# A change to a kernel

A Trainium2 kernel in raw Bass. Each change is traced through the code before it is run; then its result is given, and at the end why.

## The inputs

From the reference program:

~~~python
D_MODEL = 1024
BATCH = 1
SEQ = 256
DEPTH = 2
HEAD_DIM = 64
ROPE_DIM = HEAD_DIM // 4
ROPE_THETA = 500000.0
N_FOX_HEADS = 8
N_DSA_HEADS = 8
N_MOBA_HEADS = D_MODEL // HEAD_DIM
DSA_KV_RANK = 128
DSA_NOPE_DIM = HEAD_DIM - ROPE_DIM
DSA_V_DIM = HEAD_DIM
N_IDX_HEADS = 4
IDX_DIM = 64
DSA_TOPK_MAX = 256
MOBA_BLOCK = 256
MOBA_TOPB_MAX = 3
D_FF = 2816
CONV_WIDTH = 3
Q_BLOCK = 128
MOBA_Q_CHUNK = 16
EPS = 1e-6
N_EVEN = (DEPTH + 1) // 2
N_ODD = DEPTH // 2
FOX_WIDTH = N_FOX_HEADS * HEAD_DIM
DSA_WIDTH = N_DSA_HEADS * HEAD_DIM
EVEN_SIZES = (FOX_WIDTH, FOX_WIDTH, FOX_WIDTH, N_FOX_HEADS, DSA_WIDTH, DSA_KV_RANK, ROPE_DIM,
              N_IDX_HEADS * IDX_DIM, IDX_DIM, N_IDX_HEADS)
EVEN_IN_DIM = sum(EVEN_SIZES)
ODD_IN_DIM = 3 * N_MOBA_HEADS * HEAD_DIM
DEPTH_2 = 1
CHUNK = 64
QBLK = 128
P_DIM = 256
MLA_HEADS = 8
Q_LORA = 256
KV_LORA = 128
NOPE_D = 64
ROPE_D = 32
V_D = 64
ROPE_THETA_2 = 10000.0
ML_HEADS = 4
ML_HD = 128
ML_W = ML_HEADS * ML_HD
CONV_K = 4
def setup_inputs(seed=0):
    out = dict(first_inputs(seed))
    for name, value in second_inputs(seed + 1).items():
        if name != "x":
            out[name + "_2"] = value
    return out
def setup_inputs(seed=0):
    import zlib
    import numpy as np
    out = dict(_drawn_inputs(seed))
    spreads = {}
    factors = {'g_ckv': 4.686,
     'conv_b': 3.63,
     'q_norm_g_2': 3.416,
     'kv_norm_g_2': 2.883,
     'b_igate_2': 200.0,
     'b_router_group_2': 38.053,
     'b_router_expert_2': 15.023,
     'norm_ple_g_2': 68.219,
     'conv_b_2': 4.767,
     'mh_norm_g_2': 3.902,
     'ml_skip_2': 6.017,
     'norm_ffn_g_2': 3.465}
    for name, (base, spread) in spreads.items():
        noise = np.random.default_rng([zlib.crc32(name.encode()), seed]).standard_normal(out[name].shape)
        drawn = base * np.exp(spread * noise) if base else spread * noise
        out[name] = __import__('jax').numpy.asarray(drawn.astype(out[name].dtype))
    for name, factor in factors.items():
        out[name] = (out[name] * factor).astype(out[name].dtype)
    return out
~~~

## The kernel

This version passes the check below. Parts that the changes do not touch are left out, as marked.

~~~python
from contextlib import ExitStack
from itertools import chain
import numpy as np
import concourse.bass as bass
from concourse import mybir
ALU = mybir.AluOpType
ACT = mybir.ActivationFunctionType
F32 = mybir.dt.float32
F32R = mybir.dt.float32r
I32 = mybir.dt.int32
AX = mybir.AxisListType.X
P = 128
S = 256
DM = 1024
# ... lines 15 to 17 left out
C_ID, C_U, C_ONE = 0, 128, 256
# ... lines 19 to 22 left out
C_W = 1276
CAP = 64
NU = 7
NX = 5
UW = 2048
# ... lines 28 to 47 left out
        self.sem, self.n = sem, 0
    def inc(self, ins):
        self.n += 1
        ins.then_inc(self.sem, 1)
        return self.n
# ... lines 53 to 58 left out
    def wait_ge(self, sem, value):
        if self.seen.get(sem.name, 0) < value:
            self.seen[sem.name] = value
            self.e.wait_ge(sem, value)
class Count:
    def __init__(self, sem):
        self.sem, self.n, self.at = sem, 0, {}
    def inc(self, ins, *name):
        self.n += 1
        self.at[name] = self.n
        ins.then_inc(self.sem, 1)
def build(nc, A, out):
    with ExitStack() as ctx:
        def sb(name, shape, dt=F32):
            return ctx.enter_context(nc.sbuf_tensor(name, shape, dt))
        def sem(name):
            return ctx.enter_context(nc.semaphore(name))
        bank = [ctx.enter_context(nc.psum_tensor(f"ps{i}", [P, 512], F32)) for i in range(8)]
        full = [sem(f"full{i}") for i in range(8)]
        drained = [sem(f"drained{i}") for i in range(8)]
        ring = sb("ring", [P, NU, UW])
        loaded = [sem(f"loaded{i}") for i in range(NU + NX)]
        x = sb("x", [P, 2, DM])
        xs = sb("xs", [P, 2, DM])
        mix = xs
        cst = sb("cst", [P, C_W])
# ... lines 85 to 91 left out
        gfin = sb("gfin", [P, 2, DM])
# ... lines 93 to 101 left out
        st = sb("st", [P, 64])
        rin = sb("rin", [P, 16])
# ... lines 104 to 115 left out
        ppT = sb("ppT", [P, 2, 256])
# ... lines 117 to 120 left out
        def opened(*shapes):
            room = ExitStack()
            stages[0] += 1
            return [room] + [room.enter_context(nc.sbuf_tensor(f"{n}_{stages[0]}", sh, dt)) for n, sh, dt in shapes]
        HH = (("hh", [P, 8, S], F32R), ("hl", [P, 8, S], F32R))
        QK = (("qT", [P, 8, S], F32), ("kT", [P, 8, S], F32))
        MH = (("mh", [P, 8, S], F32R), ("ml", [P, 8, S], F32R))
        W2 = (("wh", [P, 3, 1024], F32R), ("wl", [P, 3, 1024], F32R))
        PR = (("smb", [P, 3, 384], F32), ("pb", [P, 3, 384], F32), ("ptb", [P, 3, 384], F32))
        BIG = ("big", [P, 2, 3072], F32)
        SA = ("sA", [P, 2, 2048], F32)
        MBS = ("mb", [P, 2112], F32)
        wroom, wh, wl = opened(*W2)
        r1, big1, sA1, mb1, smb1, pb1, ptb1, tops = opened(BIG, SA, MBS, *PR, ("top", [P, 768], F32))
# ... lines 135 to 139 left out
        FF = (("ffh", [P, 22, S], F32R), ("ffl", [P, 22, S], F32R), ("ft", [P, 2, S], F32), ("gq", [P, 2, S], F32))
        r1, hhf, hlf, ffh, ffl, ft, gq = opened(*HH, *FF)
        r1.close()
        r1, big2, sA2, smb2, pb2, ptb2, qT2, kT2 = opened(BIG, ("sA", [P, 2, 1024], F32), *PR, *QK)
# ... lines 144 to 148 left out
        r1, big3, sA3, mb3, smb3, pb3, ptb3 = opened(("big", [P, 6656], F32), SA, MBS, *PR)
# ... lines 150 to 153 left out
        r1.close()
        wroom.close()
        r1, S_, xg, ringx, ScT, ysh, ysl, xh, xl, smr, wsl, rsl = opened(
            ("S_", [P, 2, 2, 512], F32R), ("xg", [P, 2, 8, S], F32), ("ringx", [P, NX, UW], F32), ("ScT", [P, 4, S], F32R),
            ("ysh", [P, 2, DM], F32R), ("ysl", [P, 2, DM], F32R), ("xh", [P, 2, DM], F32R), ("xl", [P, 2, DM], F32R),
# ... lines 159 to 166 stand in the diff
            units.append((name, parts))
            return len(units) - 1
        def cols_of(W, n0, width):
            return [unit(None, (lambda v: v[:, 0:4 * width].rearrange("p (k n) -> p k n", k=4),
                                W[c * 512:(c + 1) * 512, n0:n0 + width].rearrange("(k p) n -> p k n", p=P)))
# ... lines 172 to 205 left out
        c_in2 = [split_of([unit(None, (lambda v: v[:, 0:1696].rearrange("p (k n) -> p k n", k=4)[:, :, 0:416],
# ... lines 207 to 211 left out
                 split_of([unit(None, *[((lambda v, j=j: v.rearrange("p (m k n) -> p m k n", m=2, k=8)[:, j]),
                                         W[:, 928 + (2 * i + j) * P:928 + (2 * i + j + 1) * P]
                                         .rearrange("(k p) n -> p k n", p=P)) for j in range(2)]) for i in range(2)], 1024)]
        u_uq = unit("uq", (lambda v: v[:, 0:1536].rearrange("p (k n) -> p k n", k=2),
                           A["w_uq_2"][0].rearrange("(k p) n -> p k n", p=P)))
        u_ukv = unit("ukv", (lambda v: v[:, 0:1024], A["w_ukv_2"][0]))
# ... lines 218 to 223 stand in the diff
                    (lambda v: v[:, 0:288].rearrange("p (k n) -> p k n", k=8)[:, :, 0:32],
                     A["w_router_expert_2"][0].rearrange("(k p) n -> p k n", p=P)))
        u_gu, u_dn = {}, {}
        for i in range(16):
            for c in range(2):
                for e_ in (2 * i, 2 * i + 1):
                    u_gu[c, e_] = unit(("gu", c, e_), *[
                        ((lambda v, g=g: v[:, g * 1024:(g + 1) * 1024].rearrange("p (k n) -> p k n", k=4)),
                         A[nm][0, e_].rearrange("(p k) n -> p k n", k=8)[:, 4 * c:4 * c + 4, :])
                        for g, nm in enumerate(("w_gate_e_2", "w_up_e_2"))])
# ... lines 234 to 241 stand in the diff
        order = list(range(NU))
# ... lines 243 to 249 stand in the diff
            before[u] = in_slot[k]
            in_slot[k] = u
            landed[k] += 16 * len(parts)
            place[u] = (k, landed[k])
        def unit_in(q, u):
            k, v = place[u]
# ... lines 256 to 262 stand in the diff
        s_y0, s_y1, s_silr = sem("y0_ready"), sem("y1_ready"), sem("silu_scaled")
        s_cvd = sem("conv_dve")
        s_xn = sem("x_normed")
# ... lines 266 to 279 left out
        s_sg, s_sgm = sem("gate_sig"), sem("gate_mul")
        own_d, own_a, own_p = Own(sem("dve_own")), Own(sem("act_own")), Own(sem("pool_own"))
        later, col = [], {}
        def small(dst, src):
            later.append((dst, src))
# ... lines 285 to 312 left out
        small(bff[:, :], A["b_fox_f"][0].partition_broadcast(P))
        n_early = len(later)
        small(pp[:, :, :], A["p_2"][0, 0].rearrange("(t p) d -> p t d", p=P))
        small(brt[:, 32:36], A["b_router_group_2"][0].partition_broadcast(P))
        small(brt[:, 0:32], A["b_router_expert_2"][0].partition_broadcast(P))
        small(gnf[:, :], A["norm_ffn_g_2"][0].rearrange("(p k) -> p k", k=8))
# ... lines 319 to 325 stand in the diff
            tile, r = col[name]
            return cv[:, tile, r + i:r + i + 1]
        turns, use = [0] * 8, {}
        rot = [0]
        def filled(q, *name):
            b, n = use[name]
            q.wait_ge(full[b], n + 1)
            return bank[b]
        def emptied(q, *name):
            b, n = use[name]
            q.wait_ge(drained[b], n + 1)
        def of(sems, *name):
            return sems[use[name][0]]
        prj = big1[:, :, 0:2524]
        dq = prj[:, :, 1544:2056].rearrange("p t (h d) -> p t h d", d=64)
        ckn = sA1[:, 0, 0:256].rearrange("p (t r) -> p t r", t=2)
# ... lines 342 to 394 left out
        tot = scr[:, 616:648]
        flag = scr[:, 650:651].bitcast(I32)
# ... lines 397 to 404 stand in the diff
            return rin[:, rcol[name] + t:rcol[name] + t + 1]
        head_at = {h if h < 8 else h + 2: h for h in range(16)}
# ... lines 407 to 411 left out
        SP = {g: g + 1 for g in range(32)}
        SP.update({g: 33 + h for h, g in enumerate(G["mla"])})
        z_steps = (0, 2, 4, 6, 8, 9, 10, 11)
        def tensor(e):
            q = Waits(e)
            used = Count(w_used)
            def claim(b, *name):
                n = turns[b]
                turns[b] += 1
                use[name] = (b, n)
                if n:
                    q.wait_ge(drained[b], n)
                return bank[b]
# ... lines 425 to 428 left out
            def mm(o, l, r, start, stop):
                return e.matmul(o, l, r, start=start, stop=stop)
# ... lines 431 to 442 left out
            def norm_T(name, ready):
                for i in range(4):
                    for t in range(2):
                        ready(t, i // 2)
                    b = claim(i, name, i) if name in ("fn0", "fn1") else take(name, i)
                    for j in range(4):
                        k, t = 2 * i + j // 2, j % 2
                        w = tr(b[:, j * P:(j + 1) * P], x[:, t, k * P:(k + 1) * P])
                    w.then_inc(of(full, name, i), 1)
            def added(*name):
                return lambda t, n: emptied(q, *name, t, n)
# ... lines 454 to 458 left out
            def weights(c, h_, l_, n=None):
                q.wait_ge(w_split, c + 1)
                width = chunks[c][2]
                return [v[:, c % 3, 0:width].rearrange("p (k n) -> p k n", k=n) if n else v[:, c % 3, 0:width]
                        for v in (h_, l_)]
            def tok_steps(name, norm, c0, width, hh, hl, h2, l2, banks2):
                for c in range(4):
                    wh_, wl_ = weights(c0 + c, h2, l2, 2)
                    emptied(q, norm, c)
                    for kc in range(2):
                        k = 2 * c + kc
                        for t in range(2):
                            tk = slice(t * P, (t + 1) * P)
# ... lines 472 to 485 left out
            def gemm_tok(*args, after=None):
                for i, _ in enumerate(tok_steps(*args)):
                    if i % 2 and after:
                        after()
            def gemm_fm(name, norm, c0, hh, hl, h2, l2, banks4, after=None):
                for c in range(4):
                    wh_, wl_ = weights(c0 + c, h2, l2, 2)
# ... lines 493 to 510 left out
            def out_steps(name, c0, ks, K, xh_, xl_, ready):
                for k in ks:
                    wh_, wl_ = weights(c0 + k, wh, wl)
                    ready(k)
                    for t in range(2):
                        tk = slice(t * P, (t + 1) * P)
# ... lines 517 to 537 left out
            def probs_T(g, pb):
                if g in SP:
                    q.wait_ge(s_p, SP[g])
# ... lines 541 to 569 left out
            def cumsum(name, v, n):
# ... lines 571 to 573 left out
                mm(b[:, n:2 * n], cst[:, C_U:C_U + P], v[:, 1, :], False, True).then_inc(of(full, name), 1)
            pvd = Count(s_pv)
            def side0():
# ... lines 577 to 633 left out
                q.wait_ge(s_cl, CLATE)
# ... lines 635 to 662 left out
            half = [slice(64 * (h % 2), 64 * (h % 2) + 64) for h in range(8)]
# ... lines 664 to 863 left out
            def z_pieces():
                for m in range(4):
                    wh_, wl_ = weights(c_in2[2] + m, wh, wl, 8)
# ... lines 867 to 925 left out
            for _ in out_steps((2, "out"), c_outm, range(4, 8), 8, mh3, ml3, lambda k: q.wait_ge(s_mls, k // 2 - 1)):
                pass
            norm_T("nf2", added((2, "out")))
            ur = unit_in(q, u_ur)[:, 0:288].rearrange("p (k n) -> p k n", k=8)
            b = take("route")
            for t in range(2):
                for k in range(8):
                    if t == 0 and k % 2 == 0:
                        emptied(q, "nf2", k // 2)
# ... lines 935 to 940 stand in the diff
            mm(b[:, 32:64], cst[:, C_ONE:C_ONE + P], msk[:, 0, :], True, False)
            mm(b[:, 32:64], cst[:, C_U:C_U + P], msk[:, 1, :], False, True)
            mm(b[:, 64:96], cst[:, C_ONE:C_ONE + P], msk[:, 0, :], True, False)
            mm(b[:, 64:96], cst[:, C_ONE:C_ONE + P], msk[:, 1, :], False, True).then_inc(of(full, "rank"), 1)
# ... lines 945 to 954 left out
            def slot_rows(g):
# ... lines 956 to 966 left out
                w.then_inc(of(full, "wsl", g), 1)
            def gate_up(i):
                b = take("gu", i)
                for k in range(8):
                    if k % 2 == 0:
                        emptied(q, "xg", i // 2, k // 2)
                    for h, e_ in enumerate((2 * i, 2 * i + 1)):
# ... lines 974 to 979 left out
                        if k == 3:
                            gu.inc(w, i, h)
                            unit_done[u] = (gu.sem, gu.n)
                        if k == 7 and h == 0:
                            gu.inc(w, i, h, 1)
                            unit_done[u] = (gu.sem, gu.n)
# ... lines 986 to 1010 left out
            def scatter(i):
                emptied(q, "ScT", i // 2)
                for n in range(2):
                    emptied(q, "dn", i, n)
                    for t in range(2):
# ... lines 1016 to 1019 left out
                        if i == 15:
                            w.then_inc(of(full, "moe", t, n), 1)
# ... lines 1022 to 1026 left out
            for i in range(16):
# ... lines 1028 to 1034 left out
                act_T(i)
                if i >= 1:
                    scatter(i - 1)
# ... lines 1038 to 1054 stand in the diff
            def act(o, i, f, **kw):
                return e.activation(o, i, f, **kw)
            def copy(o, i):
                return e.activation(o, i, ACT.Copy)
            def split_hi(upto, h2):
                while hi[0] < upto:
                    c = hi[0]
                    u, half, n, _ = chunks[c]
                    src = unit_in(q, u)[:, half * n:(half + 1) * n]
                    if c >= 3:
                        q.wait_ge(*chunk_done[c - 3])
                    copy(h2[:, c % 3, 0:n], src).then_inc(w_hi, 1)
                    hi[0] += 1
            def evac(o, *name, rows=P, cols=512):
                b = filled(q, *name)
                copy(o, b[0:rows, 0:cols]).then_inc(of(drained, *name), 1)
            def warm():
                act(st[:, 62:63], cst[:, C_ONE:C_ONE + 1], ACT.Sqrt)
            def roots(name, n, rows, junk):
                for i, v in enumerate(rows):
                    act(junk[:, i, :], v, ACT.Square, accum_out=st[:, i:i + 1]).then_inc(s_sq, 1)
                q.wait_ge(s_var, RV[name])
                act(st[:, 16:16 + n], st[:, 8:8 + n], ACT.Sqrt).then_inc(s_std, 1)
            def norm_T(name, hh, c0=None, h2=None):
                if c0 is not None:
                    split_hi(c0 + 1, h2)
                emptied(q, *(("cv0",) if name == "an0" else ("cv", 0)))
                for i in range(4):
                    if c0 is None and i % 2 == 0:
                        continue
                    b = filled(q, name, i)
                    for j in range(2):
                        k = 2 * i + j
                        w = act(hh[:, k, :], b[:, j * S:(j + 1) * S], ACT.Copy,
                                scale=gmid[:, k:k + 1] if name == "nm2" else gain(name, k))
                        if c0 is not None:
                            w.then_inc(s_hh, 1)
                        elif j:
                            w.then_inc(of(drained, name, i), 1)
                if c0 is not None:
                    split_hi(c0 + 3, h2)
            def probs(g, h, scale, smb, pb):
# ... lines 1097 to 1099 left out
                act(pb[:, g % 3, 0:P], smb[:, g % 3, 0:P], ACT.Exp, scale=scale, bias=nbb[:, 0, h:h + 1],
                    accum_out=rs[:, 0, h:h + 1])
                act(pb[:, g % 3, P:384], smb[:, g % 3, P:384], ACT.Exp, scale=scale, bias=nbb[:, 1, h:h + 1],
                    accum_out=rs[:, 1, h:h + 1]).then_inc(s_p, 1)
            def mix_hi(layer, g, mh):
                b = filled(q, (layer, "mixT", g), 0)
                copy(mh[:, 4 * g:4 * g + 2, :].rearrange("p k s -> p (k s)"), b[:, :]).then_inc(s_mhi, 1)
            def evac_P(g, ptb):
# ... lines 1108 to 1110 left out
                copy(ptb[:, g % 3, :], b[:, 0:384]).then_inc(of(drained, "pt", g), 1)
# ... lines 1112 to 1116 left out
            def tok_evac(name, dst, norm, width=512):
                b = filled(q, name, 1)
                act(dst, b[:, 0:width], ACT.Copy, scale=rinv_of(norm, 1)).then_inc(of(drained, name, 1), 1)
            e.dma_start(x[:, 1, :], A["x"][0, P:S, :]).then_inc(s_x1, 16)
            e.dma_start(cvr[0:8, 0, :], A["attn_norm"][0].rearrange("(r c) -> r c", c=P)).then_inc(s_c0, 16)
            def fetch():
                for i, (dst, src) in enumerate(later):
                    e.dma_start(dst, src).then_inc(s_c if i < n_early else s_cl, 16)
# ... lines 1125 to 1128 left out
            def side0():
# ... lines 1130 to 1140 left out
                q.wait_ge(s_var, RV["ckn"])
                act(st[:, 16:18], st[:, 8:10], ACT.Sqrt).then_inc(s_std, 1)
# ... lines 1143 to 1172 left out
            def even_evac(i):
                for t in range(2):
                    b, r = filled(q, ("even", i), t), rinv_of("an0", t)
                    if i == 0:
                        q.wait_ge(s_rstd, RV["an0"])
# ... lines 1178 to 1245 left out
            def ffn(l):
# ... lines 1247 to 1250 left out
                def conv(s):
                    for m in range(2):
                        emptied(q, ("ff", l, s), m)
                        act(fa[:, m, :], gq[:, m, :], ACT.Identity, scale=gain(f"cw{l}", 44 + 2 * s + m),
                            bias=gain(f"cb{l}", 2 * s + m)).then_inc(s_cva, 1)
                def gate(s):
# ... lines 1257 to 1261 left out
                def split(s):
                    for m in range(2):
                        emptied(q, ("ff", l, s), 2 + m)
                    copy(ffh[:, 2 * s:2 * s + 2, :], ft[:, :, :]).then_inc(s_ffh, 1)
# ... lines 1266 to 1279 left out
            q.wait_ge(s_rstd, RV["an1"])
# ... lines 1281 to 1322 left out
            for t in range(2):
                act(junk[:, t, :], x[:, t, :], ACT.Square, accum_out=st[:, t:t + 1]).then_inc(s_sq, 1)
            for t in range(2):
                q.wait_ge((s_y0, s_y1)[t], 1)
                act(junk[:, 2 + t, :], xs[:, t, :], ACT.Square, accum_out=st[:, 2 + t:3 + t]).then_inc(s_sq, 1)
            q.wait_ge(s_var, RV["nm2"])
            act(st[:, 16:20], st[:, 8:12], ACT.Sqrt).then_inc(s_std, 1)
            q.wait_ge(s_rstd, RV["nm2"])
# ... lines 1331 to 1334 left out
            for t in range(2):
                act(x[:, t, :], xs[:, t, :], ACT.Copy, scale=rinv_of("mid", t)).then_inc(s_xn, 1)
            def side2():
                q.wait_ge(s_var, RV["cq"])
                act(st[:, 16:20], st[:, 8:12], ACT.Sqrt).then_inc(s_std, 1)
                yield
                for c in range(3):
                    b = filled(q, "cqT", c // 2)
                    w = act(cqT[:, c, :], b[:, (c % 2) * S:(c % 2 + 1) * S], ACT.Copy,
                            scale=gain("qn2", c) if c < 2 else gain("kvn2"))
# ... lines 1345 to 1347 left out
                copy(kT3[64:96, :, :], b[64:96, 0:S].unsqueeze(1).to_broadcast([32, 8, S])).then_inc(of(drained, "krT2"), 1)
# ... lines 1349 to 1359 left out
            for m in range(4):
                emptied(q, "xm", m)
                act(xcT[:, m, :], xmT[:, m, 3:259], ACT.Identity, scale=gain("cw2", 12 + m),
                    bias=gain("cb2", m)).then_inc(s_cv2, 1)
# ... lines 1364 to 1377 left out
            for h in range(4):
                b = filled(q, "mqk", h)
                copy(mq[:, h, :], b[:, 0:S])
                act(mk[:, h, :], b[:, S:2 * S], ACT.Copy, scale=float(128.0 ** -0.5)).then_inc(of(drained, "mqk", h), 1)
# ... lines 1382 to 1407 left out
            q.wait_ge(s_var, RV["mln"])
            act(st[:, 16:24], st[:, 8:16], ACT.Sqrt).then_inc(s_std, 1)
# ... lines 1410 to 1413 left out
            for h in range(4):
                act(gsz[:, h * S:(h + 1) * S], szT[:, h, :], ACT.Copy, scale=gain("mh2", h)).then_inc(s_gsz, 1)
# ... lines 1416 to 1422 left out
            q.wait_ge(s_cl, CLATE)
            norm_T("nf2", hT)
            act(xg[:, 0, 0:4, :].rearrange("p k s -> p (k s)"), x[:, 0, :], ACT.Square, accum_out=st[:, 0:1]).then_inc(s_sq, 1)
            copy(xhk[:, 0], xk[:, 0]).then_inc(s_xhi, 1)
            q.wait_ge(s_var, RV["nf2"])
            act(st[:, 16:18], st[:, 8:10], ACT.Sqrt).then_inc(s_std, 1)
            act(st[:, 62:63], cst[:, C_ONE:C_ONE + 1], ACT.Exp)
            copy(xhk[:, 1], xk[:, 1]).then_inc(s_xhi, 1)
            q.wait_ge(s_smi, 1)
            act(scr[:, 0:80], scr[:, 0:80], ACT.Exp).then_inc(s_sme, 1)
            q.wait_ge(s_rstd, RV["nf2"])
            for t in range(2):
                act(xs[:, t, :], x[:, t, :], ACT.Copy, scale=rinv_of("nf2", t)).then_inc(s_xsa, 1)
# ... lines 1436 to 1443 left out
            def slot_rows(g):
                if g % 2:
                    if g >= 2:
                        q.wait_ge(s_ys, 2 * g - 2)
                    evac(ScT[:, 2 * (g % 2):2 * (g % 2) + 2, :].rearrange("p a s -> p (a s)"), "ScT", g)
                b = filled(q, "wsl", g)
                copy(rsl[:, 2 * g:2 * g + 2], b[:, 4:6])
                for h in range(2):
                    w = copy(wsl[64 * h:64 * h + 64, 2 * g:2 * g + 2],
# ... lines 1453 to 1458 stand in the diff
                if i % 2 == 0:
                    slot_rows(i // 2)
# ... lines 1461 to 1463 left out
                emptied(q, "wsl", i // 2)
                act(fs[:, i % 2, :], b[:, 0:S], ACT.Silu, scale=rsl[:, i:i + 1]).then_inc(s_msil, 1)
                if i < 14:
                    gather(i // 2 + 1, i % 2)
                b = filled(q, "aT", i)
# ... lines 1469 to 1494 stand in the diff
            lo = [0]
            def tt(o, a, b, op):
                own.hold(q)
                return e.tensor_tensor(o, a, b, op)
# ... lines 1499 to 1503 left out
            def stt(o, a, s, b, o1, o2):
                own.hold(q)
                return e.scalar_tensor_tensor(out=o, in0=a, scalar=s, in1=b, op0=o1, op1=o2)
            def ttr(o, a, b, o1, o2, init, ac):
                own.hold(q)
                return e.tensor_tensor_reduce(out=o, in0=a, in1=b, scale=1.0, scalar=init, op0=o1, op1=o2, accum_out=ac)
# ... lines 1510 to 1518 left out
            def evac(o, *name, rows=P, cols=512):
                b = filled(q, *name)
                cp(o, b[0:rows, 0:cols]).then_inc(of(drained, *name), 1)
            def split_lo(upto, h2, l2):
                while lo[0] < upto:
                    c = lo[0]
                    u, half, n, _ = chunks[c]
                    q.wait_ge(w_hi, c + 1)
                    tt(l2[:, c % 3, 0:n], slot[place[u][0]][:, half * n:(half + 1) * n], h2[:, c % 3, 0:n].bitcast(F32),
                       ALU.subtract).then_inc(w_split, 1)
                    lo[0] += 1
            def rinv(name, n, width, o):
                ts(st[:, 8:8 + n], st[:, 0:n], 1.0 / width, EPS, ALU.mult, ALU.add).then_inc(s_var, 1)
                q.wait_ge(s_std, RV[name])
                rcp(o, st[:, 16:16 + n]).then_inc(s_rstd, 1)
                q.wait_ge(s_rstd, RV[name])
            def norm_T(name, hh, hl=None, c0=None, h2=None, l2=None):
                if hl is not None:
                    split_lo(c0 + 1, h2, l2)
                for i in range(4):
                    if hl is None and i % 2:
                        continue
                    b = filled(q, name, i)
                    for j in range(2):
                        k = 2 * i + j
                        src = b[:, j * S:(j + 1) * S]
                        gg = gmid[:, k:k + 1] if name == "nm2" else gain(name, k)
                        if hl is None:
                            w = ts(hh[:, k, :], src, gg, None, ALU.mult)
                        else:
                            q.wait_ge(s_hh, hsplit[name] + 2 * i + 2)
                            w = stt(hl[:, k, :], src, gg, hh[:, k, :].bitcast(F32), ALU.mult, ALU.subtract)
                        if j:
                            w.then_inc(of(drained, name, i), 1)
                if hl is not None:
                    split_lo(c0 + 3, h2, l2)
                if name == "nf2":
                    own.inc(ttr(xg[:, 0, 4:8, :].rearrange("p k s -> p (k s)"), x[:, 1, :], x[:, 1, :], ALU.mult, ALU.add, 0.0,
                                st[:, 1:2]))
                if name != "nm2":
                    q.wait_ge(s_sq, SQ[name])
                    rinv(name, 2, DM, rin[:, rcol[name]:rcol[name] + 2])
            def diagonal(name):
                for t in range(2):
                    w = ts(dg[:, t * P:(t + 1) * P], ID, rinv_of(name, t), None, ALU.mult)
                w.then_inc(s_dg, 1)
# ... lines 1565 to 1577 stand in the diff
                        o = x[:, t, n * 512:(n + 1) * 512]
                        b = filled(q, *name, t, n)
                        tt(o, o, b[:, :], ALU.add).then_inc(of(drained, *name, t, n), 1)
            def rope(v, H, half, c, s, area):
                t1, t2 = v[:, :, :, 0:half], v[:, :, :, half:2 * half]
                a = [z[:, 0:2 * H * half].rearrange("p (t h d) -> p t h d", t=2, d=half) for z in area]
# ... lines 1584 to 1592 left out
            def logsig(r, z, o, a):
# ... lines 1594 to 1599 left out
                tt(o, o, a, ALU.subtract).then_inc(s_lf, 1)
# ... lines 1601 to 1605 left out
            def maxima(g, h, mask, scale, smb):
                b = filled(q, "s", g)
                if g - 3 in SP:
                    q.wait_ge(s_p, SP[g - 3])
# ... lines 1610 to 1613 left out
                ts(nbb[:, :, h:h + 1], mxb[:, :, h:h + 1], -scale, None, ALU.mult).then_inc(s_nb, 1)
            def finish(name, nh, dst, at=0):
                q.wait_ge(s_p, SP[G[name][-1]])
# ... lines 1617 to 1622 left out
            def mix_lo(layer, g, mh, ml, nhi):
                for i in range(2):
# ... lines 1625 to 1630 left out
                    tt(ml[:, k2_, :].rearrange("p k s -> p (k s)"), b[:, :],
                       mh[:, k2_, :].rearrange("p k s -> p (k s)").bitcast(F32),
                       ALU.subtract).then_inc(of(drained, (layer, "mixT", g), i), 1)
# ... lines 1634 to 1809 left out
            def ffn(l):
# ... lines 1811 to 1829 left out
                def gate(s):
# ... lines 1831 to 1892 left out
            q.wait_ge(s_cl, CLATE)
            norm_T("nm2", hh3, hl3, c_in2[0], wh, wl)
            tt(xs[:, 0, :], x[:, 0, :], gfin[:, 0, :], ALU.mult).then_inc(s_y0, 1)
            q.wait_ge(s_sq, SQ["nm2"])
            own.inc(ts(st[:, 8:10], st[:, 0:2], 1.0 / DM, EPS, ALU.mult, ALU.add))
            own.inc(ts(st[:, 10:12], st[:, 2:4], 1.0 / DM, None, ALU.mult))
            stt(st[:, 10:12], st[:, 8:10], EPS, st[:, 10:12], ALU.mult, ALU.add).then_inc(s_var, 1)
            q.wait_ge(s_std, RV["nm2"])
            rcp(rin[:, 8:12], st[:, 16:20]).then_inc(s_rstd, 1)
            q.wait_ge(s_rstd, RV["nm2"])
# ... lines 1903 to 1957 left out
            tt(ab[:, :, :, 3:4], ig.unsqueeze(3), ab[:, :, :, 0:1], ALU.subtract).then_inc(s_ab, 1)
# ... lines 1959 to 1963 left out
            def ml_1(h, g):
                j = g % 3
                b = filled(q, "sd", h)
                if g - 3 in SP:
                    q.wait_ge(s_p, SP[g - 3])
# ... lines 1969 to 2028 left out
            q.wait_ge(s_xn, 2)
# ... lines 2030 to 2044 left out
            for g in range(2):
                q.wait_ge(s_mlh, g + 1)
                tt(ml3[:, 4 + 2 * g:6 + 2 * g, :].rearrange("p k s -> p (k s)"), mlo[:, g * 512:(g + 1) * 512],
                   mh3[:, 4 + 2 * g:6 + 2 * g, :].rearrange("p k s -> p (k s)").bitcast(F32), ALU.subtract).then_inc(s_mls, 1)
# ... lines 2049 to 2061 left out
            def x_lo(t):
                q.wait_ge(s_xhi, t + 1)
                tt(xlk[:, t], xk[:, t], xhk[:, t].bitcast(F32), ALU.subtract).then_inc(s_xlo, 1)
# ... lines 2065 to 2072 left out
            tt(rl5, rl5, m5b, ALU.subtract).then_inc(s_smi, 1)
# ... lines 2074 to 2091 left out
            def select(n):
                if n >= 2:
                    filled(q, "wsl", 2 * n - 3)
                for t in range(2):
                    w = tt(S_[:, n % 2, t, :].rearrange("p (e c) -> p e c", c=64),
# ... lines 2097 to 2102 stand in the diff
                if g >= 2:
                    filled(q, "gu", 2 * g - 3)
                for k in (2 * m, 2 * m + 1):
# ... lines 2106 to 2122 left out
            tt(wt, wt, wres, ALU.subtract).then_inc(s_wt, 1)
            for part in range(2):
                gather(0, part)
            for i in range(16):
                if i % 4 == 0:
                    if i >= 4:
                        q.wait_ge(s_ys, i - 2)
                    evac(ScT[:, 0:2, :].rearrange("p a s -> p (a s)"), "ScT", i // 2)
                b = filled(q, "gu", i)
                if i >= 2:
                    filled(q, "aT", i - 2)
# ... lines 2134 to 2139 stand in the diff
                    gather(i // 2 + 1, i % 2)
                for n in range(2):
                    c = slice(n * 512, (n + 1) * 512)
                    b = filled(q, "dn", i, n)
                    q.wait_ge(s_yh, 2 * i + n + 1)
                    stt(ysl[:, i % 2, c], b[:, :], wsl[:, i:i + 1], ysh[:, i % 2, c].bitcast(F32), ALU.mult,
                        ALU.subtract).then_inc(of(drained, "dn", i, n), 1)
# ... lines 2147 to 2164 stand in the diff
            def tt(o, a, b, op):
                own_p.hold(q)
                return e.tensor_tensor(o, a, b, op)
            def rope(v, H, area, half=8, at=0):
                t1, t2 = v[:, :, :, 0:half], v[:, :, :, half:2 * half]
                a = [z[:, 0:2 * half * H].rearrange("p (t h d) -> p t h d", t=2, d=half) for z in area]
# ... lines 2171 to 2199 left out
            q.wait_ge(s_cl, CLATE)
            for n in range(2):
                emptied(q, ("ffo", 1), 1, n)
            e.tensor_tensor(xs[:, 1, :], x[:, 1, :], gfin[:, 0, :], ALU.mult).then_inc(s_y1, 1)
# ... lines 2204 to 2215 left out
        def sync(e):
            q = Waits(e)
            e.dma_start(x[:, 0, :], A["x"][0, 0:P, :]).then_inc(s_x0, 16)
# ... lines 2219 to 2226 stand in the diff
                elif before[u] is not None:
                    q.wait_ge(*unit_done[before[u]])
                elif k >= NU + 3:
                    q.wait_ge(s_mlo, 2)
                elif k >= NU:
# ... lines 2232 to 2245 stand in the diff
            e.wait_ge(drained[b], n + 1)
            with e.If(e.value_load(flag[0:1, :], min_val=0, max_val=1) > 0):
                {"PE": general_pe, "ACT": general_act, "DVE": general_dve, "SP": general_sp}[who](e)
                e.wait_ge(g_dve, 6 * 32)
# ... lines 2250 to 2276 left out
        def general_act(e):
            for i in range(4):
                e.wait_ge(g_pe, i + 1)
                for j in range(2):
                    w = e.activation(hT[:, 2 * i + j, :], bank[4 + i][:, j * S:(j + 1) * S], ACT.Copy,
                                     scale=gain("nf2", 2 * i + j))
# ... lines 2283 to 2309 left out
        def _(e):
            tensor(e)
        @block.scalar
        def _(e):
            scalar(e)
        @block.vector
        def _(e):
            vector(e)
        @block.gpsimd
        def _(e):
            gpsimd(e)
        @block.sync
        def _(e):
# ... lines 2323 to 2343 left out
~~~

## The check

Each version is built for the chip and then run in the instruction-level simulator with its race detector on. The run must end, and the outputs must be finite and agree with the reference within bounds. A version can fail by a data race, a semaphore race, a deadlock, NaN or inf, wrong values, a read of memory that it has not written, or a refusal by the build. The simulator fills memory that was never written with NaN and refuses most reads of bytes that still belong to an earlier tile.

## Change 1, to the kernel above

~~~diff
--- before.py
+++ after.py
@@ -159,8 +159,13 @@
             ("smb", [P, 3, 384], F32), ("wsl", [P, 16], F32), ("rsl", [P, 16], F32))
         hT = xg[:, 1, :, :]
         r1.close()
-        r1, whp, wlp, sg, hhp, hlp = opened(*W2, ("sg", [P, 2, 1024], F32), *HH)
+        r1, gfl, _, gw2, gw3, hhp, hlp, sg, _, gw0 = opened(
+            ("gfl", [P, DM], F32), ("gap0", [P, DM], F32), ("gw2", [P, 2, 1024], F32R), ("gw3", [P, 10, 1024], F32R), *HH,
+            ("sg", [P, 2, 1024], F32), ("gap1", [P, DM], F32), ("gw0", [P, 4, 1024], F32R))
         r1.close()
+        gate_w = [(gw0[:, 2 * c], gw0[:, 2 * c + 1]) for c in range(2)] + [(gw2[:, 0], gw2[:, 1])]
+        gate_w += [(gw3[:, 2 * c], gw3[:, 2 * c + 1]) for c in range(5)]
+        ple = gfin
         slot = [ring[:, i, :] for i in range(NU)] + [ringx[:, i, :] for i in range(NX)]
         units, chunks = [], []
         def unit(name, *parts):
@@ -218,6 +223,8 @@
         u_um = unit("um", *[((lambda v, j=j: v[:, j * 512:(j + 1) * 512].rearrange("p (h e) -> p h e", h=4)),
                              A[n][0].rearrange("h d e -> d h e")) for j, n in enumerate(("w_mq_2", "w_mk_2", "w_mv_2"))])
         c_outm = split_of(rows_of(A["w_o_2"][0], 8), 1024)
+        u_ple = unit("ple", (lambda v: v.rearrange("p (k n) -> p k n", k=2),
+                             A["w_ple_2"][0].rearrange("(k p) n -> p k n", p=P)))
         u_moe = len(units)
         u_ur = unit("ur", (lambda v: v[:, 0:288].rearrange("p (k n) -> p k n", k=8)[:, :, 32:36],
                            A["w_router_group_2"][0].rearrange("(k p) n -> p k n", p=P)),
@@ -234,8 +241,7 @@
             for e_ in (2 * i, 2 * i + 1):
                 u_dn[e_] = unit(("dn", e_), (lambda v: v.rearrange("p (k n) -> p k n", k=2),
                                              A["w_down_e_2"][0, e_].rearrange("(k p) n -> p k n", p=P)))
-        u_ple = unit("ple", (lambda v: v.rearrange("p (k n) -> p k n", k=2),
-                             A["w_ple_2"][0].rearrange("(k p) n -> p k n", p=P)))
+        u_gate = len(units)
         c_gate = [split_of(cols_of(A["w_ple_gate_2"][0], n * 512, 512), 1024) for n in range(2)]
         place, in_slot, landed = {}, [None] * (NU + NX), [0] * (NU + NX)
         before = {}
@@ -243,7 +249,7 @@
         for u, (_, parts) in enumerate(units):
             if u == u_moe:
                 order = list(range(NU, NU + NX)) + order
-            if u == u_ple:
+            if u == u_gate:
                 order = [k for k in order if k < NU]
             k = order.pop(0)
             order.append(k)
@@ -256,7 +262,7 @@
             q.wait_ge(loaded[k], v)
             return slot[k]
         s_x0, s_x1, s_c0, s_c = sem("x0_in"), sem("x1_in"), sem("consts0_in"), sem("consts_in")
-        s_cl, s_out = sem("consts_late_in"), sem("out_stored")
+        s_cl, s_gf, s_out = sem("consts_late_in"), sem("final_gain_in"), sem("out_stored")
         w_hi, w_split, w_used = sem("w_hi"), sem("w_split"), sem("w_used")
         s_sq, s_var, s_std, s_rstd = sem("squares"), sem("variance"), sem("std"), sem("rstd")
         s_xsa, s_hh, s_dg = sem("xs_act"), sem("hh_ready"), sem("diagonal_ready")
@@ -319,7 +325,6 @@
         small(big8[:, 0:4], A["b_igate_2"][0].partition_broadcast(P))
         small(big8[:, 4:8], A["b_fgate_2"][0].partition_broadcast(P))
         small(gfin[:, 0, :], A["final_norm"].partition_broadcast(P))
-        small(gfin[:, 1, :], A["final_norm_g_2"].partition_broadcast(P))
         CREADY, CLATE = 16 * n_early, 16 * (len(later) - n_early)
         CVN = (NC0, 88, 88)
         def gain(name, i=0):
@@ -397,8 +402,8 @@
         def slots_of(i, t):
             return S_[:, (i // 4) % 2, t, (i % 4) * P:(i % 4 + 1) * P]
         chunk_done, unit_done, head_done = {}, {}, {}
-        RV = {n: i + 1 for i, n in enumerate(("an0", "ckn", "fn0", "an1", "fn1", "nm2", "cq", "mln", "nf2", "np2", "fin"))}
-        SQ = {"an0": 2, "fn0": 4, "an1": 6, "fn1": 8, "nm2": 12, "nf2": 13, "np2": 15, "fin": 16}
+        RV = {n: i + 1 for i, n in enumerate(("an0", "ckn", "fn0", "an1", "fn1", "nm2", "cq", "mln", "nf2", "np2", "fin0", "fin1"))}
+        SQ = {"an0": 2, "fn0": 4, "an1": 6, "fn1": 8, "nm2": 12, "nf2": 13, "np2": 14, "fin0": 15}
         hsplit = {"an0": 0, "fn0": 8, "an1": 16, "fn1": 24, "nm2": 32, "np2": 40}
         rcol = {"an0": 0, "fn0": 2, "an1": 4, "fn1": 6, "mid": 8, "nm2": 10, "nf2": 12, "np2": 14}
         def rinv_of(name, t):
@@ -935,6 +940,14 @@
                     w = mm(b[:, t * 36:(t + 1) * 36], hT[:, k, t * P:(t + 1) * P], ur[:, k, :], k == 0, k == 7)
             w.then_inc(of(full, "route"), 1)
             unit_done[u_ur] = (of(full, "route"), use["route",][1] + 1)
+            up = unit_in(q, u_ple).rearrange("p (k n) -> p k n", k=2)
+            for t in range(2):
+                for n in range(2):
+                    b = claim(2 * t + n, "ple", t, n)
+                    for k in range(2):
+                        w = mm(b[:, :], ppT[:, k, t * P:(t + 1) * P], up[:, k, n * 512:(n + 1) * 512], k == 0, k == 1)
+                    w.then_inc(of(full, "ple", t, n), 1)
+            unit_done[u_ple] = (of(full, "ple", 1, 1), use["ple", 1, 1][1] + 1)
             q.wait_ge(s_msk, 1)
             b = take("rank")
             mm(b[:, 0:32], cst[:, C_U:C_U + P], msk[:, 0, :], True, True)
@@ -1038,17 +1051,21 @@
                 down(i)
             scatter(15)
             general(e, "PE")
-            up = unit_in(q, u_ple).rearrange("p (k n) -> p k n", k=2)
+            norm_T("np2", added("moe"))
             for t in range(2):
+                tk = slice(t * P, (t + 1) * P)
                 for n in range(2):
-                    b = claim(2 * t + n, "ple", t, n)
-                    for k in range(2):
-                        w = mm(b[:, :], ppT[:, k, t * P:(t + 1) * P], up[:, k, n * 512:(n + 1) * 512], k == 0, k == 1)
-                    w.then_inc(of(full, "ple", t, n), 1)
-            unit_done[u_ple] = (of(full, "ple", 1, 1), use["ple", 1, 1][1] + 1)
-            norm_T("np2", lambda t, n: None)
-            for n in range(2):
-                gemm_tok(("gate", n), "np2", c_gate[n], 512, hhp, hlp, whp, wlp, (4 + 2 * n, 5 + 2 * n))
+                    b = claim(2 * t + n, ("gate", n), t)
+                    for k in range(8):
+                        c = 4 * n + k // 2
+                        q.wait_ge(w_split, c_gate[0] + c + 1)
+                        if t == 0 and n == 0:
+                            emptied(q, "np2", k // 2)
+                        wh_, wl_ = (v[:, k % 2 * 512:(k % 2 + 1) * 512] for v in gate_w[c])
+                        mm(b[:, :], hhp[:, k, tk], wh_, k == 0, False)
+                        mm(b[:, :], hhp[:, k, tk], wl_, False, False)
+                        w = mm(b[:, :], hlp[:, k, tk], wh_, False, k == 7)
+                    w.then_inc(of(full, ("gate", n), t), 1)
         def scalar(e):
             q = Waits(e)
             hi = [0]
@@ -1453,6 +1470,12 @@
                              b[64 * h:64 * h + 64, 0:4].rearrange("p (j e) -> p j e", e=2)[:, :, h:h + 1]
                              .rearrange("p j e -> p (j e)"))
                     w.then_inc(of(drained, "wsl", g) if h else s_wsl, 1)
+            def gate_hi(c):
+                u, half, n, _ = chunks[c_gate[0] + c]
+                copy(gate_w[c][0], unit_in(q, u)[:, half * n:(half + 1) * n]).then_inc(w_hi, 1)
+            for t in range(2):
+                for n in range(2):
+                    evac(ple[:, t, n * 512:(n + 1) * 512], "ple", t, n)
             for part in range(2):
                 gather(0, part)
             for i in range(16):
@@ -1469,26 +1492,42 @@
                 if i >= 2:
                     filled(q, "dn", i - 2, 1)
                 copy(at2[:, i % 2, :], b[:, 0:S]).then_inc(of(drained, "aT", i), 1)
+                if i == 15:
+                    for c in range(3):
+                        gate_hi(c)
                 for n in range(2):
                     b = filled(q, "dn", i, n)
                     if i >= 2:
                         q.wait_ge(s_ys, i - 1)
                     act(ysh[:, i % 2, n * 512:(n + 1) * 512], b[:, :], ACT.Copy, scale=wsl[:, i:i + 1]).then_inc(s_yh, 1)
+            warm()
             general(e, "ACT")
-            norm_T("np2", hhp, c_gate[0], whp)
-            roots("np2", 2, [x[:, t, :] for t in range(2)], xs)
+            for i in range(4):
+                b = filled(q, "np2", i)
+                for j in range(2):
+                    k = 2 * i + j
+                    act(hhp[:, k, :], b[:, j * S:(j + 1) * S], ACT.Copy, scale=gain("np2", k)).then_inc(s_hh, 1)
+            for c in range(3, 8):
+                gate_hi(c)
+            act(xs[:, 0, :], x[:, 0, :], ACT.Square, accum_out=st[:, 0:1]).then_inc(s_sq, 1)
+            def root(name, n):
+                q.wait_ge(s_var, RV[name])
+                act(st[:, 16:16 + n], st[:, 8:8 + n], ACT.Sqrt).then_inc(s_std, 1)
+            def sigmoid(t, n):
+                b = filled(q, ("gate", n), t)
+                act(sg[:, t, n * 512:(n + 1) * 512], b[:, :], ACT.Sigmoid,
+                    scale=rinv_of("np2", t)).then_inc(of(drained, ("gate", n), t), 1)
+            root("np2", 2)
             q.wait_ge(s_rstd, RV["np2"])
-            for n in range(2):
-                for c in range(4):
-                    split_hi(min(c_gate[n] + c + 3, len(chunks)), whp)
-                for t in range(2):
-                    b = filled(q, ("gate", n), t)
-                    act(sg[:, t, n * 512:(n + 1) * 512], b[:, :], ACT.Sigmoid,
-                        scale=rinv_of("np2", t)).then_inc(of(drained, ("gate", n), t), 1)
-            q.wait_ge(s_sgm, 3)
+            for t, n in ((0, 0), (0, 1), (1, 0)):
+                sigmoid(t, n)
+            q.wait_ge(s_sgm, 2)
             act(xs[:, 0, :], x[:, 0, :], ACT.Square, accum_out=st[:, 0:1]).then_inc(s_sq, 1)
-            q.wait_ge(s_var, RV["fin"])
-            act(st[:, 16:18], st[:, 8:10], ACT.Sqrt).then_inc(s_std, 1)
+            root("fin0", 1)
+            act(st[:, 61:62], cst[:, C_ONE:C_ONE + 1], ACT.Sigmoid)
+            sigmoid(1, 1)
+            warm()
+            root("fin1", 1)
         def vector(e):
             q = Waits(e)
             own = own_d
@@ -1565,13 +1604,6 @@
             def tok_evac(name, dst, norm, width=512):
                 b = filled(q, name, 0)
                 ts(dst, b[:, 0:width], rinv_of(norm, 0), None, ALU.mult).then_inc(of(drained, name, 0), 1)
-            def norm_x(name, i, o, ready):
-                ready()
-                own.inc(ttr(xs[:, 1, :], x[:, 1, :], x[:, 1, :], ALU.mult, ALU.add, 0.0, st[:, 1:2]))
-                q.wait_ge(s_sq, SQ[name])
-                rinv(name, 2, DM, st[:, 24:26])
-                for t in range(2):
-                    stt(o[:, t, :], x[:, t, :], st[:, 24 + t:25 + t], gfin[:, i, :], ALU.mult, ALU.mult).then_inc(s_xn, 1)
             def add_x(*name):
                 for t in range(2):
                     for n in range(2):
@@ -2097,6 +2129,11 @@
                            cst[:, C_IO:C_IO + 64].unsqueeze(1).to_broadcast([P, 8, 64]),
                            key[:, t, 8 * n:8 * n + 8].unsqueeze(2).to_broadcast([P, 8, 64]), ALU.is_equal)
                 w.then_inc(s_sel, 1)
+            def gate_lo(c):
+                u, half, n, _ = chunks[c_gate[0] + c]
+                q.wait_ge(w_hi, c_gate[0] + c + 1)
+                tt(gate_w[c][1], slot[place[u][0]][:, half * n:(half + 1) * n], gate_w[c][0].bitcast(F32),
+                   ALU.subtract).then_inc(w_split, 1)
             def gather(g, part):
                 m = 2 * part
                 b = filled(q, "xg", g, m)
@@ -2134,6 +2171,9 @@
                 q.wait_ge(s_msil, i + 1)
                 stt(fa[:, i % 2, :], b[:, S:2 * S], rsl[:, i:i + 1], fs[:, i % 2, :], ALU.mult,
                     ALU.mult).then_inc(of(drained, "gu", i), 1)
+                if i == 15:
+                    for c in range(3):
+                        gate_lo(c)
                 if i % 4 == 1 and i < 12:
                     select(i // 4 + 1)
                 if i < 14:
@@ -2147,18 +2187,45 @@
             q.wait_ge(s_xsa, 2)
             add_x("moe")
             general(e, "DVE")
-            norm_T("np2", hhp, hlp, c_gate[0], whp, wlp)
+            for i in range(4):
+                b = filled(q, "np2", i)
+                for j in range(2):
+                    k = 2 * i + j
+                    q.wait_ge(s_hh, hsplit["np2"] + 2 * i + 2)
+                    w = stt(hlp[:, k, :], b[:, j * S:(j + 1) * S], gain("np2", k), hhp[:, k, :].bitcast(F32), ALU.mult,
+                            ALU.subtract)
+                w.then_inc(of(drained, "np2", i), 1)
+            for c in range(3, 8):
+                gate_lo(c)
+            own.inc(ttr(xs[:, 1, :], x[:, 1, :], x[:, 1, :], ALU.mult, ALU.add, 0.0, st[:, 1:2]))
+            q.wait_ge(s_sq, SQ["np2"])
+            rinv("np2", 2, DM, rin[:, 14:16])
+            def gated(t, n):
+                c = slice(n * 512, (n + 1) * 512)
+                emptied(q, ("gate", n), t)
+                emptied(q, "ple", t, n)
+                own.inc(tt(sg[:, t, c], sg[:, t, c], ple[:, t, c], ALU.mult))
+                tt(x[:, t, c], x[:, t, c], sg[:, t, c], ALU.add).then_inc(s_sgm, 1)
+            def half(n):
+                c = slice(n * 512, (n + 1) * 512)
+                q.wait_ge(s_sgm, 3 + n)
+                own.inc(ttr(xs[:, 1, c], x[:, 1, c], x[:, 1, c], ALU.mult, ALU.add, 0.0, st[:, 1 + n:2 + n]))
+            def last(t, n, width):
+                c = slice(n * 512, n * 512 + width)
+                stt(xs[:, t, c], x[:, t, c], st[:, 24 + t:25 + t], gfl[:, c], ALU.mult, ALU.mult).then_inc(s_xn, 1)
+            q.wait_ge(s_gf, 16)
+            for t, n in ((0, 0), (0, 1), (1, 0)):
+                gated(t, n)
+            half(0)
+            q.wait_ge(s_sq, SQ["fin0"])
+            rinv("fin0", 1, DM, st[:, 24:25])
+            last(0, 0, DM)
+            gated(1, 1)
+            half(1)
+            own.inc(tt(st[:, 0:1], st[:, 1:2], st[:, 2:3], ALU.add))
+            rinv("fin1", 1, DM, st[:, 25:26])
             for n in range(2):
-                for c in range(4):
-                    split_lo(min(c_gate[n] + c + 3, len(chunks)), whp, wlp)
-                for t in range(2):
-                    g_, o = sg[:, t, n * 512:(n + 1) * 512], x[:, t, n * 512:(n + 1) * 512]
-                    emptied(q, ("gate", n), t)
-                    b = filled(q, "ple", t, n)
-                    tt(g_, g_, b[:, :], ALU.mult).then_inc(of(drained, "ple", t, n), 1)
-                    emptied(q, "ple", t, n)
-                    tt(o, o, g_, ALU.add).then_inc(s_sgm, 1)
-            norm_x("fin", 1, xs, lambda: q.wait_ge(s_sgm, 4))
+                last(1, n, 512)
         def gpsimd(e):
             q = Waits(e)
             area = [[v[:, 1, i * 256:(i + 1) * 256] for i in range(4)] for v in (sA1, sA2)]
@@ -2219,8 +2286,6 @@
             e.dma_start(cst[:, 0:C_MA], A["const"][:, 0:C_MA]).then_inc(s_c0, 16)
             last_chunk = {u: c for c, (u, _, _, final) in enumerate(chunks) if final}
             for u, (_, parts) in enumerate(units):
-                if u == u_ple:
-                    general(e, "SP")
                 k = place[u][0]
                 if before[u] in last_chunk:
                     q.wait_ge(w_split, last_chunk[before[u]] + 1)
@@ -2232,14 +2297,17 @@
                     q.wait_ge(s_hm, 1)
                 for view, src in parts:
                     e.dma_start(view(slot[k]), src).then_inc(loaded[k], 16)
+            filled(q, "wsl", 5)
+            e.dma_start(gfl[:, :], A["final_norm_g_2"].partition_broadcast(P)).then_inc(s_gf, 16)
+            general(e, "SP")
             od = out[0].rearrange("(t p) d -> p t d", p=P)
-            for t in range(2):
-                q.wait_ge(s_xn, 3 + t)
-                e.dma_start(od[:, t, :], xs[:, t, :]).then_inc(s_out, 16)
-            e.wait_ge(s_out, 32)
+            for i, (t, n, width) in enumerate(((0, 0, DM), (1, 0, 512), (1, 512, 512))):
+                q.wait_ge(s_xn, 3 + i)
+                e.dma_start(od[:, t, n:n + width], xs[:, t, n:n + width]).then_inc(s_out, 16)
+            e.wait_ge(s_out, 48)
         g_pe, g_act, g_dve = sem("general_pe"), sem("general_act"), sem("general_dve")
         g_w = [sem(f"general_w{i}") for i in range(3)]
-        wb = [ring[:, i, :] for i in range(3)]
+        wb = [ring[:, i, :] for i in range(NU) if i not in [place[u_gate + j][0] for j in range(4)]]
         def general(e, who):
             e.wait_ge(s_flag, 1)
             b, n = use["moe", 1, 1]
~~~

### Trace

1. Hunks in order.
 - Tail stage reopened as gfl, gap0, gw2, gw3, hhp, hlp, sg, gap1, gw0. `gate_w` holds 8 hi/lo pairs and `ple = gfin`.
 - `u_ple` moves before `u_moe`. `u_gate` marks the ring filter. Semaphore `s_gf` is new. The `gfin[:, 1]` load is dropped.
 - RV ends fin0, fin1; SQ np2 is 14 and fin0 15.
 - PE: ple matmuls move after route, and gate matmuls use banks 2t+n.
 - ACT: `gate_hi`, ple evacuation, a new tail.
 - DVE: `gate_lo`, `gated`, `half`, `last`.
 - SP: gfl DMA, general moved, three stores. `wb` avoids the gate slots.

2. Overlay map, in bytes per partition from the common base. Old: S_ 0–8192, xg 8192–24576 (hT from 16384), ringx 24576–65536, ScT –69632, ysh –77824, ysl –86016, xh –94208, xl –102400, the rest –107136. New: gfl 0–4096, gap0 –8192, gw2 –16384, gw3 –57344, hhp –65536, hlp –73728, sg –81920, gap1 –86016, gw0 –102400. The peak shrinks, so space is no concern. gfl is S_[:,0], gw2 is xg[:,0], gw3 is hT plus ringx 0–3, hhp is ringx 4, hlp is ScT plus ysh[:,0], sg is ysh[:,1] plus ysl[:,0], gw0 is xh and xl.

3. Does the gfl DMA hit live S_? Set n=2 (i=8..11, g=4,5) is the last in S_[:,0]; select(3) writes S_[:,1]. SP does `filled(q, "wsl", 5)`. The same rule guards `select`: n=2 waits wsl 1, the last reader of set 0. PE matmuls complete in program order, as the Trainium skill states, so the earlier gathers of g=4,5 are done too. Closed by the wsl 5 wait.

4. Do early chunks 0–2 overwrite xh, xl or xg[:,0]? `gate_hi` runs at i == 15 after `b = filled(q, "aT", i)` with i=15. On PE act_T(15) follows gate_up(15), and that needs the last gather (g=7, drained at i=12,13). All PE reads of those bytes have completed. DVE's `gate_lo` waits `w_hi`, so it inherits that order.

5. Could these copies deadlock on their loads? MoE has 1+64+32 = 97 units over 12 slots, ringx first. 97 mod 12 = 1, so the filtered ring order begins at cycle position 5, and the four gate units replace MoE indices 89–92: dn 28, dn 29, gu(0,30), gu(0,31). down(14) precedes act_T(15) on PE, and gate_up(15) does too, so units 0 and 1 can load before ACT blocks. SP has only MoE units before them, the last being dn 31 in the slot of index 84, dn 27. DVE's fa stt for i=15 precedes `gate_lo`, so aT 15 does not wait on it. No cycle.

6. Chunk numbering: 4 units of 2 chunks make 8. PE reads c = 4n + k//2, half k%2, and waits `w_split` c_gate[0]+c+1. w_hi must stand at c_gate[0] beforehand: all earlier chunks feed PE gemms, and an overshoot would have waited on gate loads in the passing code. The late `split_hi` calls are left out.

7. Chunks 3–7, hhp and hlp are written after `filled(q, "np2", i)`. PE issues np2 after scatter(15), so ringx, ScT, ysh, ysl and hT readers have finished. sg is written only after a gate matmul. hT in the general path is rebuilt before these writes on ACT. The rest of the general bodies is left out.

8. ple early: ACT evacuates banks 0–3 into gfin. Is gfin[:,0] still read by `xs = x * gfin`? ACT waited `(s_y0, s_y1)[t]` for both rows in the nm2 squares, so both readers are done. gfin[:,1] has no writer or reader left from the removed load. DVE reads ple after `emptied(q, "ple", t, n)`. ppT's evacuation is left out, and so is the wait ordering it; its PE stage waits `s_cl` long before.

9. Bank turns: each ple claim gets one drain from ACT `evac`, each gate claim one from `sigmoid`, each np2 bank one from DVE after `s_hh` covers both ACT reads. If "rank" rotates onto a ple bank, it waits on ACT's evac, which needs only the ple matmuls issued earlier on PE. `u_ple` in SP order waits only on an older ring slot; its successor waits `unit_done[u_ple]`, which PE sets before MoE.

10. norm_T np2 used `lambda t, n: None`; now `added("moe")` waits each (t, i//2) drain, covering the columns transposed. DVE's ttr over x[:,1] follows its own add_x: DVE has waited np2 full, which PE sent after the moe drains, so the read is not the stale same-engine case.

11. Final sums. s_sq: nf2 13, np2 14, fin0 15. DVE waits 14 before changing x[:,0], so ACT's first square is complete. s_sgm counts (0,0)=1, (0,1)=2, (1,0)=3, (1,1)=4. ACT squares x[:,0] at 2; `half(0)` waits 3 and `half(1)` 4. ACT overwrites st[:,0:1] only after s_sgm 2, past DVE's np2 variance read.

12. s_var, s_std and s_rstd rise one each for np2 (10), fin0 (11), fin1 (12). fin1 has no ACT square: st[:,1] and st[:,2] are DVE sums joined by tt, with own counts held at each use. st[:,8] is rewritten only after `s_std` 11; st[:,16] is rewritten on ACT only after s_var 12, which follows DVE's s_rstd 11 wait.

13. Does ACT block DVE's tail? ACT runs root fin0, then sigmoid(1,1), then root fin1. DVE runs rinv fin0, last(0), gated(1,1), half(1), rinv fin1. The orders match. Row 0 of xs was ACT junk until s_sq 15, waited before `last(0, 0, DM)`. Row 1 junk is DVE's own, held.

14. Stores: s_xn stands at 2, then 3, 4, 5; SP waits 3+i and then s_out 48. `wb` keeps 7−4 = 3 slots, matching `g_w`. gfl is waited through `s_gf` 16.

15. Operands: gate_w views are F32R of 1024 and PE takes 512 per matmul, one bank. DVE takes a single PSUM input in every new instruction. No engine rule is broken.

16. No fault follows from the printed lines. The riskiest access is the early write of gw0 and gw2 over xh, xl and xg[:,0], closed by ACT's `filled(q, "aT", i)` at i=15. Remaining doubt sits in the left-out general bodies, `take`, and ppT's ordering. The forecast is a pass.

Verdict before the run: it passes the check (chance of passing: 79 in 100).

### Result

The version passed the check. It also gave the right result on a Trainium2 chip.

## Why change 1 passed

A near version failed with a data race:

~~~text
PsumBankConflict: PSUM bank conflict (core 0): DVE READ(ps6) and the earlier Activation READ(ps6) both use PSUM bank 6, partitions 0-31, and nothing orders them: the earlier instruction is Activation instruction #788 and engine DVE is only synchronized with Activation instructions through #787.
Prior Instruction I-9712 : ACT Activation out=[dt.float32r@hh_13_set+256:[[2048, 128], [1, 256]]] in=[dt.float32@ps6_set+256:[[512, 128], [1, 256]], 0, dt.float32@cv_set+57:[[384, 128], [1, 1]], 0] func=ActivationFunctionType.Copy  update:S[hh_ready]++1
[cut]
~~~

From that version to this one:

~~~diff
--- before.py
+++ after.py
@@ -1525,5 +1525,5 @@
             act(xs[:, 0, :], x[:, 0, :], ACT.Square, accum_out=st[:, 0:1]).then_inc(s_sq, 1)
             root("fin0", 1)
-            act(st[:, 62:63], cst[:, C_ONE:C_ONE + 1], ACT.Sigmoid)
+            act(st[:, 61:62], cst[:, C_ONE:C_ONE + 1], ACT.Sigmoid)
             sigmoid(1, 1)
             warm()
@@ -2192,5 +2192,5 @@
                 for j in range(2):
                     k = 2 * i + j
-                    q.wait_ge(s_hh, hsplit["np2"] + k + 1)
+                    q.wait_ge(s_hh, hsplit["np2"] + 2 * i + 2)
                     w = stt(hlp[:, k, :], b[:, j * S:(j + 1) * S], gain("np2", k), hhp[:, k, :].bitcast(F32), ALU.mult,
                             ALU.subtract)
~~~

The delicate place is the np2 stage, where ACT and DVE both read each transposed PSUM bank. For one `i`, ACT makes two reads of `b`, each with `.then_inc(s_hh, 1)`, and DVE reads the same bank in the `stt` into `hlp`. The line that keeps them apart is `q.wait_ge(s_hh, hsplit["np2"] + 2 * i + 2)`. With `hsplit["np2"]` 40 and `i` 0, DVE's first read waits for 42, so both ACT reads are complete.

The near version waited for `hsplit["np2"] + k + 1`. At `k` 0 that is 41, which only the first ACT read satisfies. The message fits: ACT I-9712 writes `hh_13_set+256` and reads `ps6_set+256`, the second half of the bank (`j` 1), while DVE is synchronized only through #787, one short of #788. The DVE reader is cut off; it is likely the `stt` for `k` 0. The halves are disjoint columns, which does not help.

The deciding rule is in the Trainium skill's PSUM page and in the message: two engines may not touch one bank and quadrant at once, reads against reads included. The skill reports the hardware raising `PSUM_COLLISION` for this. The near version on a chip: not run.

The trace in hindsight. The forecast was right. Step 9 touched on it in one clause, about the drain and not DVE's first read: the np2 drain comes "after `s_hh` covers both ACT reads". It gave no numbers; the waits are for 42, 44, 46 and 48 for `i` 0 to 3. Step 16 named a different access as riskiest.

Step 2 is false at "The peak shrinks": the tail room grows from 49152 to 102400 bytes, still under the MoE room's 107136. Step 15 is false at "DVE takes a single PSUM input in every new instruction": only the np2 `stt` reads PSUM; `gate_lo`, `gated`, `half` and `last` read SBUF only.

Steps 3, 4, 6 and 8 leaned partly on left-out PE, `split_hi` or ppT lines. The clean run found no race there; whether it entered the general bodies is not shown.

To carry over. When two engines each make several reads of one PSUM bank and a counter orders them, check that the first read of the second engine waits for the last read of the first, and not just for the read of its own columns.
